# Reworked start-up of the first projection: split first loads, half-chunk x handoff, separate a_norm row, moved parameter DMAs, PE warm-up matmuls

A Trainium2 kernel in raw Bass, reviewed for correctness before it was run.

## The reference

~~~python
import jax, jax.numpy as jnp
from jax import lax
import numpy as np
D_MODEL = 2048
BATCH = 1
SEQ = 256
DEPTH = 2
N_A_LAYERS = max(1, DEPTH // 2)
N_B_LAYERS = DEPTH - N_A_LAYERS
D_SGU = D_MODEL
SGU_CHUNK = 128
SGU_GROUPS = 16
SGU_GROUP_DIM = D_SGU // SGU_GROUPS
HEAD_DIM = 128
N_HEADS = D_MODEL // HEAD_DIM
MOBA_BLOCK = 256
MOBA_TOPK = 3
Q_CHUNK = 8
D_FF = -(-8 * D_MODEL // (3 * 256)) * 256
EPS = 1e-6
kernel_name = "yoco_sgu_moba_hybrid"
def rms_norm(x, g):
    xf = x.astype(jnp.float32)
    y = xf * lax.rsqrt(jnp.mean(xf * xf, axis=-1, keepdims=True) + EPS)
    return (y * g.astype(jnp.float32)).astype(x.dtype)
def layer_norm(x, g, b):
    xf = x.astype(jnp.float32)
    mu = jnp.mean(xf, axis=-1, keepdims=True)
    var = jnp.mean(jnp.square(xf - mu), axis=-1, keepdims=True)
    y = (xf - mu) * lax.rsqrt(var + EPS)
    return (y * g.astype(jnp.float32) + b.astype(jnp.float32)).astype(x.dtype)
def swiglu_ffn(x, norm_g, w_gate, w_up, w_down):
    h = rms_norm(x, norm_g)
    return (jax.nn.silu(h @ w_gate) * (h @ w_up)) @ w_down
def chunked_sgu_mixer(x, norm_g, w_in, ln_g, ln_b, w_s, b_s, w_out):
    B, S, _ = x.shape
    n_chunks = S // SGU_CHUNK
    z = jax.nn.gelu(rms_norm(x, norm_g) @ w_in)
    u, v = jnp.split(z, 2, axis=-1)
    v = layer_norm(v, ln_g, ln_b)
    v = v.reshape(B, n_chunks, SGU_CHUNK, SGU_GROUPS, SGU_GROUP_DIM)
    causal = jnp.tril(jnp.ones((SGU_CHUNK, SGU_CHUNK), dtype=w_s.dtype))
    w = w_s * causal
    mixed = jnp.einsum('gts,bcsgd->bctgd', w, v) + b_s.T[None, None, :, :, None]
    gate = mixed.reshape(B, S, D_SGU)
    return (u * gate) @ w_out
def shared_kv(x, kv_norm, w_k, w_v, k_norm):
    B, S, _ = x.shape
    h = rms_norm(x, kv_norm)
    k = rms_norm((h @ w_k).reshape(B, S, N_HEADS, HEAD_DIM), k_norm).transpose(0, 2, 1, 3)
    v = (h @ w_v).reshape(B, S, N_HEADS, HEAD_DIM).transpose(0, 2, 1, 3)
    n_blocks = -(-S // MOBA_BLOCK)
    pad = n_blocks * MOBA_BLOCK - S
    k = jnp.pad(k, ((0, 0), (0, 0), (0, pad), (0, 0)))
    v = jnp.pad(v, ((0, 0), (0, 0), (0, pad), (0, 0)))
    k_blk = k.reshape(B, N_HEADS, n_blocks, MOBA_BLOCK, HEAD_DIM)
    v_blk = v.reshape(B, N_HEADS, n_blocks, MOBA_BLOCK, HEAD_DIM)
    k_mean = jnp.mean(k_blk.astype(jnp.float32), axis=3).astype(k_blk.dtype)
    return k_blk, v_blk, k_mean
def moba_attention(x, norm_g, w_q, q_norm, w_o, k_blk, v_blk, k_mean):
    B, S, _ = x.shape
    n_blocks = k_blk.shape[2]
    n_sel = min(MOBA_TOPK, n_blocks - 1)
    n_chunks = S // Q_CHUNK
    q = rms_norm((rms_norm(x, norm_g) @ w_q).reshape(B, S, N_HEADS, HEAD_DIM), q_norm)
    q = (q * (HEAD_DIM ** -0.5)).transpose(0, 2, 1, 3)
    q_c = q.reshape(B, N_HEADS, n_chunks, Q_CHUNK, HEAD_DIM).transpose(2, 0, 1, 3, 4)
    xs = (jnp.arange(n_chunks, dtype=jnp.int32), q_c)
    if n_sel > 0:
        q_block = jnp.arange(S) // MOBA_BLOCK
        gate = jnp.einsum('bhsd,bhnd->bhsn', q, k_mean).astype(jnp.float32)
        past = jnp.arange(n_blocks)[None, :] < q_block[:, None]
        gate = jnp.where(past, gate, -jnp.inf)
        top_val, top_idx = lax.top_k(gate, n_sel)
        valid = jnp.isfinite(top_val)
        to_chunks = lambda a: a.reshape(B, N_HEADS, n_chunks, Q_CHUNK, n_sel).transpose(2, 0, 1, 3, 4)
        xs = xs + (to_chunks(top_idx), to_chunks(valid))
    b_idx = jnp.arange(B)[:, None, None, None]
    h_idx = jnp.arange(N_HEADS)[None, :, None, None]
    def attend(args):
        c, qc = args[0], args[1]
        q_pos = c * Q_CHUNK + jnp.arange(Q_CHUNK)
        blk = (c * Q_CHUNK) // MOBA_BLOCK
        k_own = lax.dynamic_index_in_dim(k_blk, blk, axis=2, keepdims=False)
        v_own = lax.dynamic_index_in_dim(v_blk, blk, axis=2, keepdims=False)
        k_pos = blk * MOBA_BLOCK + jnp.arange(MOBA_BLOCK)
        s_own = jnp.einsum('bhqd,bhkd->bhqk', qc, k_own).astype(jnp.float32)
        s_own = jnp.where(k_pos[None, :] <= q_pos[:, None], s_own, -jnp.inf)
        if n_sel == 0:
            p = jax.nn.softmax(s_own, axis=-1).astype(qc.dtype)
            return jnp.einsum('bhqk,bhkd->bhqd', p, v_own)
        idx, ok = args[2], args[3]
        k_sel = k_blk[b_idx, h_idx, idx]
        v_sel = v_blk[b_idx, h_idx, idx]
        s_sel = jnp.einsum('bhqd,bhqnkd->bhqnk', qc, k_sel).astype(jnp.float32)
        s_sel = jnp.where(ok[..., None], s_sel, -jnp.inf)
        s_sel = s_sel.reshape(B, N_HEADS, Q_CHUNK, n_sel * MOBA_BLOCK)
        p = jax.nn.softmax(jnp.concatenate([s_own, s_sel], axis=-1), axis=-1).astype(qc.dtype)
        p_own = p[..., :MOBA_BLOCK]
        p_sel = p[..., MOBA_BLOCK:].reshape(B, N_HEADS, Q_CHUNK, n_sel, MOBA_BLOCK)
        return (jnp.einsum('bhqk,bhkd->bhqd', p_own, v_own)
                + jnp.einsum('bhqnk,bhqnkd->bhqd', p_sel, v_sel))
    out = lax.map(attend, xs)
    out = out.transpose(1, 0, 3, 2, 4).reshape(B, S, D_MODEL)
    return out @ w_o
def setup_inputs(seed: int = 0) -> dict:
    key = jax.random.key(seed)
    ks = iter(jax.random.split(key, 32))
    f32 = jnp.float32
    nrm = lambda shape, scale: jax.random.normal(next(ks), shape, f32) * scale
    gain = lambda shape: 1.0 + 0.02 * jax.random.normal(next(ks), shape, f32)
    return {
        "x": jax.random.normal(next(ks), (BATCH, SEQ, D_MODEL), f32),
        "a_norm": gain((N_A_LAYERS, D_MODEL)),
        "a_w_in": nrm((N_A_LAYERS, D_MODEL, 2 * D_SGU), D_MODEL ** -0.5),
        "a_ln_g": gain((N_A_LAYERS, D_SGU)),
        "a_ln_b": nrm((N_A_LAYERS, D_SGU), 0.02),
        "a_w_s": nrm((N_A_LAYERS, SGU_GROUPS, SGU_CHUNK, SGU_CHUNK), SGU_CHUNK ** -0.5),
        "a_b_s": gain((N_A_LAYERS, SGU_GROUPS, SGU_CHUNK)),
        "a_w_out": nrm((N_A_LAYERS, D_SGU, D_MODEL), D_SGU ** -0.5),
        "kv_norm": gain((D_MODEL,)),
        "w_k": nrm((D_MODEL, D_MODEL), D_MODEL ** -0.5),
        "w_v": nrm((D_MODEL, D_MODEL), D_MODEL ** -0.5),
        "k_norm": gain((HEAD_DIM,)),
        "b_norm": gain((N_B_LAYERS, D_MODEL)),
        "b_w_q": nrm((N_B_LAYERS, D_MODEL, D_MODEL), D_MODEL ** -0.5),
        "b_q_norm": gain((N_B_LAYERS, HEAD_DIM)),
        "b_w_o": nrm((N_B_LAYERS, D_MODEL, D_MODEL), D_MODEL ** -0.5),
        "ffn_norm": gain((DEPTH, D_MODEL)),
        "ffn_w_gate": nrm((DEPTH, D_MODEL, D_FF), D_MODEL ** -0.5),
        "ffn_w_up": nrm((DEPTH, D_MODEL, D_FF), D_MODEL ** -0.5),
        "ffn_w_down": nrm((DEPTH, D_FF, D_MODEL), D_FF ** -0.5),
    }
def reference(x, a_norm, a_w_in, a_ln_g, a_ln_b, a_w_s, a_b_s, a_w_out,
              kv_norm, w_k, w_v, k_norm, b_norm, b_w_q, b_q_norm, b_w_o,
              ffn_norm, ffn_w_gate, ffn_w_up, ffn_w_down):
    kv = None
    for layer in range(DEPTH):
        if layer < N_A_LAYERS:
            i = layer
            x = x + chunked_sgu_mixer(x, a_norm[i], a_w_in[i], a_ln_g[i], a_ln_b[i],
                                      a_w_s[i], a_b_s[i], a_w_out[i])
        else:
            if kv is None:
                kv = shared_kv(x, kv_norm, w_k, w_v, k_norm)
            i = layer - N_A_LAYERS
            x = x + moba_attention(x, b_norm[i], b_w_q[i], b_q_norm[i], b_w_o[i], *kv)
        x = x + swiglu_ffn(x, ffn_norm[layer], ffn_w_gate[layer], ffn_w_up[layer], ffn_w_down[layer])
    return x
_drawn_inputs = setup_inputs
def setup_inputs(seed=0):
    import zlib
    import numpy as np
    out = dict(_drawn_inputs(seed))
    spreads = {}
    factors = {'a_norm': 3.049,
     'a_ln_g': 7.11,
     'a_ln_b': 6.998,
     'a_b_s': 4.636,
     'kv_norm': 8.0,
     'k_norm': 8.0,
     'b_norm': 8.0,
     'b_q_norm': 8.0,
     'ffn_norm': 3.37}
    for name, (base, spread) in spreads.items():
        noise = np.random.default_rng([zlib.crc32(name.encode()), seed]).standard_normal(out[name].shape)
        drawn = base * np.exp(spread * noise) if base else spread * noise
        out[name] = __import__('jax').numpy.asarray(drawn.astype(out[name].dtype))
    for name, factor in factors.items():
        out[name] = (out[name] * factor).astype(out[name].dtype)
    return out
~~~

## The kernel before

This version passed the check below.

Parts that the change does not touch are left out, as marked.

~~~python
from contextlib import ExitStack
import concourse.bass as bass
from concourse import mybir
F32 = mybir.dt.float32
F32R = mybir.dt.float32r
ACT = mybir.ActivationFunctionType
ALU = mybir.AluOpType
AX_X = mybir.AxisListType.X
P = 128
CH = 512
HG = 2
RAW = 4
RING = 4
EPS = 1e-6
NEG = -1e30
LINE = 512
FIRST = 16512
SMALL = 1088
class Tally:
    def __init__(self, engine, sem):
        self.engine, self.sem = engine, sem
        self.base = self.n = self.per = 0
        self.i = None
    def inc(self, instruction):
        instruction.then_inc(self.sem, 1)
        self.n += 1
        return instruction
    def wait(self):
        count = self.base + self.n
        self.engine.wait_ge(self.sem, count if self.i is None else self.i * self.per + count)
# ... lines 31 to 36 left out
def yoco_kernel(nc, x, a_norm, a_w_in, a_ln_g, a_ln_b, a_w_s, a_b_s, a_w_out, kv_norm, w_k, w_v, k_norm,
                b_norm, b_w_q, b_q_norm, b_w_o, ffn_norm, ffn_w_gate, ffn_w_up, ffn_w_down, out):
    _, S, D = x.shape
    F = ffn_w_gate.shape[2]
    G = a_w_s.shape[1]
    TT = S // P
    KB = D // P
    FB = F // P
    NC = D // CH
    NF = F // CH
    HPC = CH // P
    assert TT == 2 and KB == 16 and NC == 4 and G == KB and HPC == 4 and k_norm.shape[0] == P
    assert a_w_s.shape[2] == P and FB % 4 == 0 and (2 * FB // HG) % RING == 0
    PHASES = [("v", NC, KB), ("u", NC, KB), ("wout", NC, KB), ("gu0", 2 * NF, KB), ("down0", NC, FB),
# ... lines 51 to 61 left out
    WO_FIRST = [(0, 0), (0, 1), (0, 2), (1, 0), (1, 1), (1, 2), (0, 3), (1, 3)]
# ... lines 63 to 74 left out
    with ExitStack() as ctx:
        def sb(name, shape, dt, scope=ctx):
            return scope.enter_context(nc.sbuf_tensor(name, shape, dt))
        def sem(name):
            return ctx.enter_context(nc.semaphore(name))
# ... lines 80 to 86 left out
        stage = sb("stage", [P, TT, CH], F32)
        ident = sb("ident", [P, P], F32)
        junk_b = sb("junk_b", [P, CH], mybir.dt.bfloat16)
        gains = sb("gains", [P, 6 * KB], F32)
        head_gain = sb("head_gain", [P, 2], F32)
        sums = sb("sums", [P, 4, TT, NC], F32)
        rstd = sb("rstd", [P, 4, TT], F32)
        power = sb("power", [P, 8], F32)
# ... lines 95 to 102 left out
        sb("edge_high", [P, (-SMALL % LINE) // 4], F32)
        A_NORM, KV_NORM, B_NORM, FFN0, FFN1, B_S = (n * KB for n in range(6))
        with ExitStack() as part:
            g_hi = sb("g_hi", [P, KB, S], F32R, part)
            g_lo = sb("g_lo", [P, KB, S], F32R, part)
            v_nat = sb("v_nat", [P, TT, D], F32, part)
            ln_gain = sb("ln_gain", [P, D], F32, part)
            ln_bias = sb("ln_bias", [P, D], F32, part)
            w_sT = sb("w_sT", [P, G, P], F32, part)
            u_nat = sb("u_nat", [P, TT, CH], F32, part)
        with ExitStack() as part:
            w_s_nat = sb("w_s_nat", [P, G, P], F32, part)
            junk_a = sb("junk_a", [P, D], F32, part)
            rows = sb("rows", [6 * KB, P], F32, part)
        with ExitStack() as part:
            h_hi = sb("h_hi", [P, FB, S], F32R, part)
            h_lo = sb("h_lo", [P, FB, S], F32R, part)
        with ExitStack() as part:
            o_hi = sb("o_hi", [P, KB, S], F32R, part)
            o_lo = sb("o_lo", [P, KB, S], F32R, part)
            val = sb("val", [P, TT, D], F32, part)
            k_nat = sb("k_nat", [P, TT, HPC, P], F32, part)
            q_nat = sb("q_nat", [P, TT, HPC, P], F32, part)
            kT = sb("kT", [P, HPC, S], F32, part)
            qT = sb("qT", [P, HPC, S], F32, part)
            sq_nat = sb("sq_nat", [P, TT, HPC, P], F32, part)
# ... lines 129 to 132 left out
        acc = [[ctx.enter_context(nc.psum_tensor(f"acc{s}_{t}", [P, CH], F32)) for t in range(TT)] for s in range(3)]
        tr = [ctx.enter_context(nc.psum_tensor(f"tr{j}", [P, CH], F32)) for j in range(2)]
        x_banks = [tr, acc[2], acc[1], tr]
        raw_landed = [sem(f"raw_landed{s}") for s in range(RAW)]
        hi_split = sem("hi_split")
        lo_split = sem("lo_split")
        w_used = sem("w_used")
        staged = sem("staged")
        transposed = sem("transposed")
        lhs_hi = sem("lhs_hi")
        lhs_lo = sem("lhs_lo")
        res_saved = sem("res_saved")
        x_landed = [sem(f"x_landed{c}") for c in range(NC)]
        rows_landed, ws_landed, ln_landed = sem("rows_landed"), sem("ws_landed"), sem("ln_landed")
        hgain_landed = sem("hgain_landed")
        ident_ready, mask_ready, ws_masked = sem("ident_ready"), sem("mask_ready"), sem("ws_masked")
        rows_transposed, gains_ready = sem("rows_transposed"), sem("gains_ready")
        sums_ready = sem("sums_ready")
        ms_ready = sem("ms_ready")
        rstd_ready = sem("rstd_ready")
        wsT_done, wsT_ready = sem("wsT_done"), sem("wsT_ready")
        v_ready, mv_ready, ln_rstd_ready, ln_done = sem("v_ready"), sem("mv_ready"), sem("ln_rstd_ready"), sem("ln_done")
        u_ready, mixed = sem("u_ready"), sem("mixed")
        silu_ready = sem("silu_ready")
        val_ready = sem("val_ready")
        kq_raw, kq_squared, kq_ss, kq_rs = sem("kq_raw"), sem("kq_squared"), sem("kq_ss"), sem("kq_rs")
        kq_normed, kq_transposed, kq_ready = sem("kq_normed"), sem("kq_transposed"), sem("kq_ready")
# ... lines 160 to 162 left out
        stored = sem("stored")
        block = ctx.enter_context(nc.Block())
        @block.sync
        def _(sp):
            def load(slot, src, prev_hg):
                if prev_hg is not None:
                    sp.wait_ge(lo_split, prev_hg)
                sp.dma_start(raw[:, slot, :, :], src).then_inc(raw_landed[slot], 16)
            def load_unit(w, col, hg0, after_down=False):
                for j in range(KB // 4):
                    back = 2 if after_down and j < 2 else 6
                    load(j, w[:, 4 * j:4 * j + 4, bass.ds(col, CH)], hg0 + 2 * j - back)
            for n, v in enumerate((a_norm[0, :], kv_norm, b_norm[0, :], ffn_norm[0, :], ffn_norm[1, :])):
                sp.dma_start(rows[n * KB:(n + 1) * KB, :], v.rearrange("(k p) -> k p", p=P)).then_inc(rows_landed, 16)
            sp.dma_start(rows[5 * KB:6 * KB, :], a_b_s[0, :, :]).then_inc(rows_landed, 16)
            def load_x(c):
                sp.dma_start(res[:, :, c * CH:(c + 1) * CH], x_tiles[:, :, c * CH:(c + 1) * CH])\
                    .then_inc(x_landed[c], 16)
            for j, chunks in enumerate(((0,), (1, 2), (3,), ())):
                for c in chunks:
                    load_x(c)
                load(j, w_in_v[:, 4 * j:4 * j + 4, 0:CH], None)
            with sp.Fori(1, NC) as i:
                load_unit(w_in_v, i * CH, i * 8)
            with sp.Fori(0, NC) as i:
                load_unit(w_in_u, i * CH, i * 8 + hg_before["u"])
            with sp.Fori(0, NC) as i:
                load_unit(w_out_k, i * CH, i * 8 + hg_before["wout"])
            def gate_up(layer):
                base = hg_before[f"gu{layer}"]
                with sp.Fori(0, NF) as i:
                    load_unit(w_gate_k[layer], i * CH, i * 16 + base)
                    load_unit(w_up_k[layer], i * CH, i * 16 + (base + 8))
            def down(layer):
                base = hg_before[f"down{layer}"]
                per = FB // 4
                for c0 in range(0, NC, 2):
                    for g in range(2 * per):
                        hg0 = base + c0 * FB // HG + 2 * g
                        back = 2 if g < 2 and c0 else 6
                        c = c0 + g // per
                        k = 4 * (g % per)
# ... lines 205 to 207 left out
            base = hg_before["qkv"]
            load_unit(w_v_k, 0, base, after_down=True)
            load_unit(w_k_k, 0, base + 8)
            load_unit(w_q_k, 0, base + 16)
            with sp.Fori(1, NC) as i:
                load_unit(w_v_k, i * CH, i * 24 + base)
                load_unit(w_k_k, i * CH, i * 24 + (base + 8))
                load_unit(w_q_k, i * CH, i * 24 + (base + 16))
            for n, (c, g) in enumerate(WO_FIRST):
                load(n % RAW, w_o_k[:, 4 * g:4 * g + 4, c * CH:(c + 1) * CH], hg_before["wo"] + 2 * n - 6)
            with sp.Fori(2, NC) as i:
                load_unit(w_o_k, i * CH, i * 8 + hg_before["wo"])
            gate_up(1)
            down(1)
            for c in range(NC):
                sp.wait_ge(staged, batches["out"] + c + 1 - NC)
                sp.dma_start(out_tiles[:, :, c * CH:(c + 1) * CH], res[:, :, c * CH:(c + 1) * CH])\
                    .then_inc(stored, 16)
            sp.wait_ge(stored, 16 * NC)
        @block.gpsimd
        def _(pool):
            step = Tally(pool, pool_step)
            step.inc(nc.gpsimd.memset(ident[:, :], 0.0))
            step.inc(nc.gpsimd.memset(power[:, :], -0.5))
            step.wait()
            nc.gpsimd.affine_select(out=ident[:, :], in_=ident[:, :], compare_op=ALU.not_equal, fill=1.0,
                                    base=0, pattern=[[-1, P]], channel_multiplier=1).then_inc(ident_ready, 1)
            pool.wait_ge(ws_landed, 16)
            nc.gpsimd.affine_select(out=w_s_nat[:, :, :], in_=w_s_nat[:, :, :], compare_op=ALU.is_ge, fill=0.0,
                                    base=0, pattern=[[0, G], [-1, P]], channel_multiplier=1).then_inc(ws_masked, 1)
            def inverse_root(dst, src, scale, eps, done):
                step.inc(nc.gpsimd.tensor_scalar(dst, src, scale, eps, ALU.mult, ALU.add))
                step.wait()
                nc.gpsimd.tensor_tensor(dst, dst, power[:, 0:dst.shape[1]], ALU.pow).then_inc(done, 1)
            def norm(n):
                pool.wait_ge(ms_ready, n + 1)
                inverse_root(rstd[:, n, :], rstd[:, n, :], 1.0 / D, EPS, rstd_ready)
            norm(0)
            pool.wait_ge(mv_ready, 1)
            inverse_root(ln_rstd[:, :], ln_mv[:, :, 1], 1.0, EPS, ln_rstd_ready)
            norm(1)
            norm(2)
            step.inc(nc.gpsimd.memset(mask[:, :, :], 0.0))
            step.wait()
            for n in (0, 2):
                nc.gpsimd.affine_select(out=mask[:, n, :], in_=mask[:, n, :], compare_op=ALU.is_ge, fill=NEG,
                                        base=0, pattern=[[-1, P]], channel_multiplier=1).then_inc(mask_ready, 1)
            def head_norms(i):
                for n, (scale, eps) in enumerate(((1.0 / P, EPS), (1.0, EPS * P))):
                    pool.wait_ge(kq_ss, i * 2 + (n + 1))
                    src = head_ss[:, n, :, :].rearrange("p t h -> p (t h)")
                    dst = head_rs[:, n, :, :].rearrange("p t h -> p (t h)")
                    inverse_root(dst, src, scale, eps, kq_rs)
            for i in range(NC):
                head_norms(i)
            norm(3)
        @block.scalar
        def _(act):
            step = Tally(act, act_step)
            slot_n = list(slot_before["v"])
            def split(m, j, slot_count=None, gain=None):
                raw_slot = j // 2 % RAW
                if j % 2 == 0:
                    act.wait_ge(raw_landed[raw_slot], slot_count)
                if not (isinstance(m, int) and m < RING):
                    act.wait_ge(w_used, m - (RING - 1))
                src = raw[:, raw_slot, (j % 2) * HG:(j % 2 + 1) * HG, :]
                dst = w_hi[:, j % RING, :, :]
                if gain is None:
                    nc.scalar.activation(dst, src, ACT.Copy).then_inc(hi_split, 1)
                    return
                for k in range(HG):
                    kb = HG * (j % (KB // HG)) + k
                    ins = nc.scalar.activation(dst[:, k, :], src[:, k, :], ACT.Copy,
                                               scale=gains[:, gain + kb:gain + kb + 1])
                ins.then_inc(hi_split, 1)
            def unit(m0, counts, hooks, j0=0, n=KB // HG, gain=None):
                for j in range(n):
                    split(m0 + j, j0 + j, counts[j // 2], gain)
# ... lines 287 to 294 left out
            def lhs_hi_part(b, hi, kb, gain=None, banks=tr):
                act.wait_ge(transposed, b + 1)
                for j in range(2):
                    if gain is None:
                        dst = hi[:, bass.ds(kb + 2 * j, 2), :].rearrange("p k s -> p (k s)")
                        ins = nc.scalar.activation(dst, banks[j][:, :], ACT.Copy)
                    else:
                        for k in range(2):
                            kk = kb + 2 * j + k
                            ins = nc.scalar.activation(hi[:, kk, :], banks[j][:, k * S:(k + 1) * S], ACT.Copy,
                                                       scale=gains[:, gain + kk:gain + kk + 1])
                ins.then_inc(lhs_hi, 1)
            def save_chunk(n, c, b):
                act.wait_ge(staged, b + 1 - NC)
                nc.scalar.activation(res[:, :, c * CH:(c + 1) * CH], stage[:, :, :], ACT.Copy)
                step.inc(nc.scalar.activation(junk_b[:, :], stage[:, 0, :], ACT.Square,
                                              accum_out=sums[:, n, 0, c:c + 1]))
                step.wait()
                nc.scalar.activation(junk_b[:, :], stage[:, 1, :], ACT.Square,
                                     accum_out=sums[:, n, 1, c:c + 1]).then_inc(res_saved, 1)
            act.dma_start(head_gain[:, 0:1], k_norm.rearrange("(p a) -> p a", a=1)).then_inc(hgain_landed, 16)
            act.dma_start(head_gain[:, 1:2], b_q_norm[0, :].rearrange("(p a) -> p a", a=1)).then_inc(hgain_landed, 16)
            act.wait_ge(rows_transposed, 1)
            nc.scalar.activation(gains[:, :], acc[0][0][:, 0:6 * KB], ACT.Copy).then_inc(gains_ready, 1)
            act.wait_ge(gains_ready, 1)
            def x_hi_part(c):
                lhs_hi_part(c, a_hi, HPC * c, A_NORM, x_banks[c])
            def read_v(c):
                act.wait_ge(w_used, hg_before["v"] + 8 * (c + 1))
                act.wait_ge(rstd_ready, 1)
                for t in range(TT):
                    ins = nc.scalar.activation(v_nat[:, t, c * CH:(c + 1) * CH], acc[c % 2][t][:, :],
                                               ACT.Gelu_apprx_tanh, scale=rstd[:, 0, t:t + 1])
                ins.then_inc(v_ready, 1)
            def x_squares():
                act.dma_start(w_s_nat[:, :, :], a_w_s[0, :, :, :].rearrange("g t s -> t g s")).then_inc(ws_landed, 16)
                act.dma_start(ln_gain[:, :], a_ln_g[0, :].partition_broadcast(P)).then_inc(ln_landed, 16)
                act.dma_start(ln_bias[:, :], a_ln_b[0, :].partition_broadcast(P)).then_inc(ln_landed, 16)
                for t in range(TT):
                    for c in range(NC):
                        act.wait_ge(x_landed[c], 16)
                    ins = nc.scalar.activation(junk_a[:, :], res[:, t, :], ACT.Square,
                                               accum_out=sums[:, 0, t, 0:1])
                    if t < TT - 1:
                        step.inc(ins)
                        step.wait()
                ins.then_inc(sums_ready, 1)
            x_hi_part(0)
            for c in range(NC):
                hooks = {3: [lambda c=c: read_v(c - 1)]} if c else {
                    0: [lambda: x_hi_part(1)], 1: [lambda: x_hi_part(2)], 2: [lambda: x_hi_part(3)], 3: [x_squares]}
                unit(hg_before["v"] + 8 * c, landed(NC, n=c), hooks)
            advance(NC)
            def take_wsT():
                act.wait_ge(wsT_done, 1)
                for n, bank in enumerate((tr[0], tr[1], acc[2][0], acc[2][1])):
                    ins = nc.scalar.activation(w_sT[:, 4 * n:4 * n + 4, :].rearrange("p g s -> p (g s)"),
                                               bank[:, :], ACT.Copy)
                ins.then_inc(wsT_ready, 1)
            def read_u(c):
                act.wait_ge(w_used, hg_before["u"] + 8 * (c + 1))
                if c:
                    act.wait_ge(staged, c)
                for t in range(TT):
                    ins = nc.scalar.activation(u_nat[:, t, :], acc[c % 2][t][:, :],
                                               ACT.Gelu_apprx_tanh, scale=rstd[:, 0, t:t + 1])
                ins.then_inc(u_ready, 1)
            for c in range(NC):
                hooks = {3: [lambda c=c: read_u(c - 1)] if c else [lambda: read_v(NC - 1), take_wsT]}
                if c:
                    hooks[7] = [lambda c=c: lhs_hi_part(batches["gated"] + c - 1, g_hi, HPC * (c - 1))]
                unit(hg_before["u"] + 8 * c, landed(NC, n=c), hooks)
            advance(NC)
            for c in range(NC):
                hooks = {3: [lambda c=c: save_chunk(1, c - 1, batches["x1"] + c - 1) if c else read_u(NC - 1)],
                         7: [lambda c=c: lhs_hi_part(batches["x1"] + c - 1, a_hi, HPC * (c - 1), FFN0) if c
                             else lhs_hi_part(batches["gated"] + NC - 1, g_hi, HPC * (NC - 1))]}
                unit(hg_before["wout"] + 8 * c, landed(NC, n=c), hooks)
# ... lines 373 to 505 left out
        def _(dve):
            step = Tally(dve, dve_step)
            def split(m, j, gain=None):
                dve.wait_ge(hi_split, m + 1)
                src = raw[:, j // 2 % RAW, (j % 2) * HG:(j % 2 + 1) * HG, :]
                hi, lo = w_hi[:, j % RING, :, :].bitcast(F32), w_lo[:, j % RING, :, :]
                if gain is None:
                    nc.vector.tensor_tensor(lo, src, hi, ALU.subtract).then_inc(lo_split, 1)
                    return
                for k in range(HG):
# ... lines 516 to 519 left out
                ins.then_inc(lo_split, 1)
            def unit(m0, hooks, j0=0, n=KB // HG, gain=None):
                for j in range(n):
                    split(m0 + j, j0 + j, gain)
                    for work in hooks.get(j, ()):
                        work()
            def lhs_lo_part(b, hi, lo, kb, gain=None, banks=tr):
                dve.wait_ge(lhs_hi, b + 1)
                for j in range(2):
                    if gain is None:
# ... lines 530 to 532 left out
                    else:
                        for k in range(2):
                            kk = kb + 2 * j + k
                            ins = nc.vector.scalar_tensor_tensor(
                                out=lo[:, kk, :], in0=banks[j][:, k * S:(k + 1) * S],
                                scalar=gains[:, gain + kk:gain + kk + 1], in1=hi[:, kk, :].bitcast(F32),
                                op0=ALU.mult, op1=ALU.subtract)
                ins.then_inc(lhs_lo, 1)
            def add_residual(phase, n_hg, c, b, saved, in_place=False, done=None):
                dve.wait_ge(w_used, hg_before[phase] + (done or n_hg * (c + 1)))
                if not in_place:
                    dve.wait_ge(transposed, b)
                    if saved:
                        dve.wait_ge(res_saved, saved)
                for t in range(TT):
                    old = res[:, t, c * CH:(c + 1) * CH]
# ... lines 549 to 551 left out
            def total_squares(n, saved):
                dve.wait_ge(res_saved, saved)
                nc.vector.tensor_reduce(rstd[:, n, :], sums[:, n, :, :], AX_X, ALU.add).then_inc(ms_ready, 1)
            dve.wait_ge(gains_ready, 1)
            def x_lo_part(c):
                lhs_lo_part(c, a_hi, a_lo, HPC * c, A_NORM, x_banks[c])
            def x_squares():
                dve.wait_ge(sums_ready, 1)
                nc.vector.tensor_copy(rstd[:, 0, :], sums[:, 0, :, 0]).then_inc(ms_ready, 1)
            def v_stats(c):
                dve.wait_ge(v_ready, c + 1)
                for t in range(TT):
                    step.inc(nc.vector.bn_stats(ln_stats[:, t, c, :], v_nat[:, t, c * CH:(c + 1) * CH]))
                if c == NC - 1:
                    step.wait()
                    for t in range(TT):
                        ins = nc.vector.bn_aggr(ln_mv[:, t, :], ln_stats[:, t, :, :].rearrange("p c s -> p (c s)"))
                    ins.then_inc(mv_ready, 1)
            def layer_norm(c):
                dve.wait_ge(ln_rstd_ready, 1)
                dve.wait_ge(ln_landed, 32)
                part = slice(c * CH, (c + 1) * CH)
                for t in range(TT):
                    step.inc(nc.vector.tensor_scalar(v_nat[:, t, part], v_nat[:, t, part], ln_mv[:, t, 0:1],
                                                     ln_rstd[:, t:t + 1], ALU.subtract, ALU.mult))
                step.wait()
                for t in range(TT):
                    step.inc(nc.vector.tensor_tensor(v_nat[:, t, part], v_nat[:, t, part], ln_gain[:, part], ALU.mult))
                step.wait()
                for t in range(TT):
                    ins = nc.vector.tensor_tensor(v_nat[:, t, part], v_nat[:, t, part], ln_bias[:, part], ALU.add)
                ins.then_inc(ln_done, 1)
            def gate(c):
                dve.wait_ge(mixed, c + 1)
                dve.wait_ge(u_ready, c + 1)
                dve.wait_ge(transposed, batches["gated"] + c)
                for t in range(TT):
                    for g in range(HPC):
                        cols = slice(g * P, (g + 1) * P)
                        col = B_S + HPC * c + g
                        ins = nc.vector.scalar_tensor_tensor(
                            out=stage[:, t, cols], in0=tr[t][:, cols], scalar=gains[:, col:col + 1],
                            in1=u_nat[:, t, cols], op0=ALU.add, op1=ALU.mult)
                ins.then_inc(staged, 1)
            x_lo_part(0)
            for c in range(NC):
                hooks = {5: [lambda c=c: v_stats(c - 1)]} if c else {
                    0: [lambda: x_lo_part(1)], 1: [lambda: x_lo_part(2)], 2: [lambda: x_lo_part(3)], 4: [x_squares]}
                unit(hg_before["v"] + 8 * c, hooks)
            for c in range(NC):
                if c == 0:
                    hooks = {5: [lambda: v_stats(NC - 1)], 7: [lambda: layer_norm(0)]}
                else:
                    hooks = {5: [lambda c=c: layer_norm(c)],
                             7: [lambda c=c: gate(c - 1),
                                 lambda c=c: lhs_lo_part(batches["gated"] + c - 1, g_hi, g_lo, HPC * (c - 1))]}
                unit(hg_before["u"] + 8 * c, hooks)
            for c in range(NC):
                if c == 0:
                    hooks = {7: [lambda: gate(NC - 1),
                                 lambda: lhs_lo_part(batches["gated"] + NC - 1, g_hi, g_lo, HPC * (NC - 1))]}
                else:
                    hooks = {3: [lambda c=c: add_residual("wout", 8, c - 1, batches["x1"] + c - 1, c - 1)],
                             7: [lambda c=c: lhs_lo_part(batches["x1"] + c - 1, a_hi, a_lo, HPC * (c - 1), FFN0)]}
                unit(hg_before["wout"] + 8 * c, hooks)
            def gate_up(layer, norm, first_hooks):
                base, b0 = hg_before[f"gu{layer}"], batches[f"h{layer}"]
                def hidden(i, u_end):
                    dve.wait_ge(w_used, u_end)
                    dve.wait_ge(silu_ready, i + (NF * layer + 1))
                    for t in range(TT):
                        ins = nc.vector.scalar_tensor_tensor(
                            out=stage[:, t, :], in0=acc[1][t][:, :], scalar=rstd[:, norm, t:t + 1],
                            in1=stage[:, t, :], op0=ALU.mult, op1=ALU.mult)
                    ins.then_inc(staged, 1)
                def body(i, first):
# ... lines 628 to 657 left out
            def square_sums(i, n):
                dve.wait_ge(kq_squared, i * 2 + (n + 1))
                nc.vector.tensor_reduce(head_ss[:, n, :, :], sq_nat[:, :, :, :], AX_X, ALU.add).then_inc(kq_ss, 1)
            def norm_heads(i, n):
                dve.wait_ge(kq_rs, i * 2 + (n + 1))
                nat = (k_nat, q_nat)[n][:, :, :, :].rearrange("p t h d -> p (t h) d")
                rs = head_rs[:, n, :, :].rearrange("p t (h a) -> p (t h) a", a=1).to_broadcast([P, TT * HPC, P])
                nc.vector.tensor_tensor(nat, nat, rs, ALU.mult).then_inc(kq_normed, 1)
            def maxima(i, h):
                dve.wait_ge(scored, i * HPC + (h + 1))
                step.inc(nc.vector.tensor_tensor(score[:, :, :].rearrange("p n s -> p (n s)"), tr[0][:, 0:3 * P],
                                                 mask[:, :, :].rearrange("p n s -> p (n s)"), ALU.add))
                step.wait()
                for t, (a, b) in enumerate(((0, 1), (1, 3))):
                    ins = nc.vector.tensor_reduce(neg_max[:, t:t + 1], score[:, a:b, :].rearrange("p n s -> p (n s)"),
                                                  AX_X, ALU.max, negate=True)
                ins.then_inc(maxed, 1)
            def head_output(i, h):
                dve.wait_ge(exped, i * HPC + (h + 1))
                step.inc(nc.vector.reciprocal(row_inv[:, :], row_sum[:, :]))
                step.wait()
                dve.wait_ge(pv_done, i * HPC + (h + 1))
                if h == 0:
                    dve.wait_ge(transposed, i + batches["o"])
                    dve.wait_ge(res_saved, 2 * NC)
                for t in range(TT):
                    ins = nc.vector.tensor_scalar(stage[:, t, h * P:(h + 1) * P], tr[1][:, t * P:(t + 1) * P],
# ... lines 685 to 708 left out
            qkv_body(0, True)
            dve.wait_ge(mask_ready, 2)
            with dve.Fori(1, NC) as i:
                step.enter(i, 2 * HPC, first=1)
# ... lines 713 to 735 left out
        def _(pe):
            def half_group(m, hi, lo, s, j, slot, n):
                pe.wait_ge(lo_split, m + 1)
                for k in range(HG):
                    kb = HG * j + k
                    for t in range(TT):
                        tok = slice(t * P, (t + 1) * P)
                        nc.tensor.matmul(acc[s][t][:, :], hi[:, kb, tok], w_hi[:, slot, k, :],
                                         start=kb == 0, stop=False)
                        nc.tensor.matmul(acc[s][t][:, :], hi[:, kb, tok], w_lo[:, slot, k, :],
                                         start=False, stop=False)
                        ins = nc.tensor.matmul(acc[s][t][:, :], lo[:, kb, tok], w_hi[:, slot, k, :],
                                               start=False, stop=kb == HG * n - 1)
                ins.then_inc(w_used, 1)
            def unit(m0, hi, lo, s, hooks={}, lhs_waits={}, j0=0, n=KB // HG):
                for j in range(n):
                    if j in lhs_waits:
                        pe.wait_ge(lhs_lo, lhs_waits[j])
                    half_group(m0 + j, hi, lo, s, j, (j0 + j) % RING, n)
                    for work in hooks.get(j, ()):
                        work()
            def transpose_batch(b, src=None, banks=tr):
                if src is None:
                    pe.wait_ge(staged, b + 1 - NC)
                    pe.wait_ge(lhs_lo, b)
                for j in range(2):
                    for k in range(2):
                        for t in range(TT):
                            blk = slice((2 * j + k) * P, (2 * j + k + 1) * P)
                            from_ = stage[:, t, blk] if src is None else src[:, t, blk]
                            ins = nc.tensor.transpose(banks[j][:, k * S + t * P:k * S + (t + 1) * P], from_, ident[:, :])
                ins.then_inc(transposed, 1)
            pe.wait_ge(ident_ready, 1)
            pe.wait_ge(rows_landed, 6 * 16)
            nc.tensor.transpose(acc[0][0][:, 0:6 * KB], rows[:, :], ident[0:6 * KB, 0:6 * KB]).then_inc(rows_transposed, 1)
            def transpose_x(c):
                pe.wait_ge(x_landed[c], 16)
                if c == NC - 1:
                    pe.wait_ge(lhs_lo, 1)
                transpose_batch(c, res[:, :, c * CH:(c + 1) * CH], x_banks[c])
            for c in range(NC - 1):
                transpose_x(c)
            pe.wait_ge(gains_ready, 1)
            unit(hg_before["v"], a_hi, a_lo, 0,
                 {0: [lambda: transpose_x(NC - 1)]},
                 {0: 1, 2: 2, 4: 3, 6: 4})
            unit(hg_before["v"] + 8, a_hi, a_lo, 1)
            with pe.Fori(1, NC // 2) as i:
                for s in range(2):
                    pe.wait_ge(v_ready, i * 2 + (s - 1))
                    unit(i * 16 + (hg_before["v"] + 8 * s), a_hi, a_lo, s)
            pe.wait_ge(ws_masked, 1)
            for n, bank in enumerate((tr[0], tr[1], acc[2][0], acc[2][1])):
                for g in range(4):
                    ins = nc.tensor.transpose(bank[:, g * P:(g + 1) * P], w_s_nat[:, 4 * n + g, :], ident[:, :])
            ins.then_inc(wsT_done, 1)
            def mix(c):
                pe.wait_ge(ln_done, c + 1)
                if c == 0:
                    pe.wait_ge(wsT_ready, 1)
                pe.wait_ge(lhs_lo, batches["gated"] + c)
                for t in range(TT):
                    for g in range(HPC):
                        gg = HPC * c + g
                        ins = nc.tensor.matmul(tr[t][:, g * P:(g + 1) * P], w_sT[:, gg, :],
                                               v_nat[:, t, gg * P:(gg + 1) * P], start=True, stop=True)
                ins.then_inc(mixed, 1)
            def gated_hooks(c):
                return {3: [lambda: mix(c)], 4 if c == NC - 1 else 5: [lambda: transpose_batch(batches["gated"] + c)]}
            for c in range(NC):
                if c < 2:
                    pe.wait_ge(v_ready, NC - 1 + c)
                else:
                    pe.wait_ge(u_ready, c - 1)
                unit(hg_before["u"] + 8 * c, a_hi, a_lo, c % 2, gated_hooks(c - 1) if c else {})
            last = batches["gated"] + NC - 1
            pe.wait_ge(u_ready, NC - 1)
# ... lines 813 to 842 left out
            def transpose_heads(i, n):
                pe.wait_ge(kq_normed, i * 2 + (n + 1))
                if n == 0:
                    pe.wait_ge(lhs_lo, i + batches["o"])
                else:
                    pe.wait_ge(kq_ready, i * 2 + 1)
# ... lines 849 to 854 left out
            def scores(i, h):
# ... lines 856 to 860 left out
                nc.tensor.matmul(tr[0][:, P:3 * P], qT[:, h, P:2 * P], kT[:, h, 0:2 * P],
                                 start=True, stop=True).then_inc(scored, 1)
            def transpose_probs(i, h):
                pe.wait_ge(exped, i * HPC + (h + 1))
# ... lines 865 to 869 left out
            def values(i, h):
# ... lines 871 to 875 left out
                nc.tensor.matmul(tr[1][:, P:2 * P], probT[:, 1, :], v[0], start=True, stop=False)
                nc.tensor.matmul(tr[1][:, P:2 * P], probT[:, 2, :], v[1], start=False, stop=True).then_inc(pv_done, 1)
            def attention_hooks(i):
                hooks = {3: [lambda: transpose_heads(i, 0)], 5: [lambda: transpose_heads(i, 1)]}
# ... lines 880 to 907 left out
            hooks[11].append(lambda: transpose_batch(batches["o"] + g))
            pe.wait_ge(lhs_lo, batches["o"] + g)
            pe.wait_ge(val_ready, NC)
            pe.wait_ge(kq_raw, 2 * NC - 1)
            for n, (c, kg) in enumerate(WO_FIRST):
                if kg == 3 and c == 0:
                    pe.wait_ge(lhs_lo, batches["o"] + NC)
                for j in range(2):
                    half_group(hg_before["wo"] + 2 * n + j, o_hi, o_lo, c, 2 * kg + j, (2 * n + j) % RING, KB // HG)
# ... lines 917 to 926 left out
_INS = ["x", "a_norm", "a_w_in", "a_ln_g", "a_ln_b", "a_w_s", "a_b_s", "a_w_out", "kv_norm", "w_k", "w_v", "k_norm",
        "b_norm", "b_w_q", "b_q_norm", "b_w_o", "ffn_norm", "ffn_w_gate", "ffn_w_up", "ffn_w_down"]
def kernel(**inputs):
# ... lines 930 to 935 left out
    for name in _INS:
        a = _np.ascontiguousarray(inputs[name])
        arrays[f"in_{name}_dram"] = a
        args.append(nc.dram_tensor(f"in_{name}_dram", a.shape, _mybir.dt.from_np(a.dtype), kind="ExternalInput").ap())
    shape = tuple(inputs["x"].shape)
    args.append(nc.dram_tensor("out_0_dram", shape, _mybir.dt.float32, kind="ExternalOutput").ap())
# ... lines 942 to 945 left out
~~~

## The change

The change shortens the time before the first real matmul. It loads `a_norm` and the first half of weight slot 0 on their own, hands over the first x chunk in two halves, and interleaves the other x transposes with the first unit's half groups. The remaining gains are transposed later into `acc[2][0]`. The sums of squares move to the second column chunk, the `w_s` and layer-norm parameter loads move to the GPSIMD queue, and dummy identity matmuls keep the PE busy while it waits.

~~~diff
--- before.py
+++ after.py
@@ -112,9 +112,10 @@
             u_nat = sb("u_nat", [P, TT, CH], F32, part)
         with ExitStack() as part:
             w_s_nat = sb("w_s_nat", [P, G, P], F32, part)
             junk_a = sb("junk_a", [P, D], F32, part)
-            rows = sb("rows", [6 * KB, P], F32, part)
+            rows = sb("rows", [5 * KB, P], F32, part)
+            a_row = sb("a_row", [KB, P], F32, part)
         with ExitStack() as part:
             h_hi = sb("h_hi", [P, FB, S], F32R, part)
             h_lo = sb("h_lo", [P, FB, S], F32R, part)
         with ExitStack() as part:
@@ -143,8 +144,10 @@
         lhs_lo = sem("lhs_lo")
         res_saved = sem("res_saved")
         x_landed = [sem(f"x_landed{c}") for c in range(NC)]
         rows_landed, ws_landed, ln_landed = sem("rows_landed"), sem("ws_landed"), sem("ln_landed")
+        a_row_landed, first_landed = sem("a_row_landed"), sem("first_landed")
+        x0_transposed, x0_hi, x0_lo = sem("x0_transposed"), sem("x0_hi"), sem("x0_lo")
         hgain_landed = sem("hgain_landed")
         ident_ready, mask_ready, ws_masked = sem("ident_ready"), sem("mask_ready"), sem("ws_masked")
         rows_transposed, gains_ready = sem("rows_transposed"), sem("gains_ready")
         sums_ready = sem("sums_ready")
@@ -171,17 +174,17 @@
             def load_unit(w, col, hg0, after_down=False):
                 for j in range(KB // 4):
                     back = 2 if after_down and j < 2 else 6
                     load(j, w[:, 4 * j:4 * j + 4, bass.ds(col, CH)], hg0 + 2 * j - back)
-            for n, v in enumerate((a_norm[0, :], kv_norm, b_norm[0, :], ffn_norm[0, :], ffn_norm[1, :])):
-                sp.dma_start(rows[n * KB:(n + 1) * KB, :], v.rearrange("(k p) -> k p", p=P)).then_inc(rows_landed, 16)
-            sp.dma_start(rows[5 * KB:6 * KB, :], a_b_s[0, :, :]).then_inc(rows_landed, 16)
+            sp.dma_start(a_row[:, :], a_norm[0, :].rearrange("(k p) -> k p", p=P)).then_inc(a_row_landed, 16)
             def load_x(c):
                 sp.dma_start(res[:, :, c * CH:(c + 1) * CH], x_tiles[:, :, c * CH:(c + 1) * CH])\
                     .then_inc(x_landed[c], 16)
-            for j, chunks in enumerate(((0,), (1, 2), (3,), ())):
-                for c in chunks:
-                    load_x(c)
+            load_x(0)
+            sp.dma_start(raw[:, 0, 0:HG, :], w_in_v[:, 0:HG, 0:CH]).then_inc(first_landed, 16)
+            sp.dma_start(raw[:, 0, HG:2 * HG, :], w_in_v[:, HG:2 * HG, 0:CH]).then_inc(raw_landed[0], 16)
+            for j in range(1, NC):
+                load_x(j)
                 load(j, w_in_v[:, 4 * j:4 * j + 4, 0:CH], None)
             with sp.Fori(1, NC) as i:
                 load_unit(w_in_v, i * CH, i * 8)
             with sp.Fori(0, NC) as i:
@@ -231,19 +234,22 @@
             step.inc(nc.gpsimd.memset(power[:, :], -0.5))
             step.wait()
             nc.gpsimd.affine_select(out=ident[:, :], in_=ident[:, :], compare_op=ALU.not_equal, fill=1.0,
                                     base=0, pattern=[[-1, P]], channel_multiplier=1).then_inc(ident_ready, 1)
-            pool.wait_ge(ws_landed, 16)
-            nc.gpsimd.affine_select(out=w_s_nat[:, :, :], in_=w_s_nat[:, :, :], compare_op=ALU.is_ge, fill=0.0,
-                                    base=0, pattern=[[0, G], [-1, P]], channel_multiplier=1).then_inc(ws_masked, 1)
             def inverse_root(dst, src, scale, eps, done):
                 step.inc(nc.gpsimd.tensor_scalar(dst, src, scale, eps, ALU.mult, ALU.add))
                 step.wait()
                 nc.gpsimd.tensor_tensor(dst, dst, power[:, 0:dst.shape[1]], ALU.pow).then_inc(done, 1)
             def norm(n):
                 pool.wait_ge(ms_ready, n + 1)
                 inverse_root(rstd[:, n, :], rstd[:, n, :], 1.0 / D, EPS, rstd_ready)
             norm(0)
+            pool.dma_start(w_s_nat[:, :, :], a_w_s[0, :, :, :].rearrange("g t s -> t g s")).then_inc(ws_landed, 16)
+            pool.dma_start(ln_gain[:, :], a_ln_g[0, :].partition_broadcast(P)).then_inc(ln_landed, 16)
+            pool.dma_start(ln_bias[:, :], a_ln_b[0, :].partition_broadcast(P)).then_inc(ln_landed, 16)
+            pool.wait_ge(ws_landed, 16)
+            nc.gpsimd.affine_select(out=w_s_nat[:, :, :], in_=w_s_nat[:, :, :], compare_op=ALU.is_ge, fill=0.0,
+                                    base=0, pattern=[[0, G], [-1, P]], channel_multiplier=1).then_inc(ws_masked, 1)
             pool.wait_ge(mv_ready, 1)
             inverse_root(ln_rstd[:, :], ln_mv[:, :, 1], 1.0, EPS, ln_rstd_ready)
             norm(1)
             norm(2)
@@ -266,9 +272,11 @@
             step = Tally(act, act_step)
             slot_n = list(slot_before["v"])
             def split(m, j, slot_count=None, gain=None):
                 raw_slot = j // 2 % RAW
-                if j % 2 == 0:
+                if isinstance(m, int) and m == 0:
+                    act.wait_ge(first_landed, 16)
+                elif j % 2 == 0 or isinstance(m, int) and m == 1:
                     act.wait_ge(raw_landed[raw_slot], slot_count)
                 if not (isinstance(m, int) and m < RING):
                     act.wait_ge(w_used, m - (RING - 1))
                 src = raw[:, raw_slot, (j % 2) * HG:(j % 2 + 1) * HG, :]
@@ -311,13 +319,26 @@
                                               accum_out=sums[:, n, 0, c:c + 1]))
                 step.wait()
                 nc.scalar.activation(junk_b[:, :], stage[:, 1, :], ACT.Square,
                                      accum_out=sums[:, n, 1, c:c + 1]).then_inc(res_saved, 1)
+            for n, v in enumerate((kv_norm, b_norm[0, :], ffn_norm[0, :], ffn_norm[1, :])):
+                act.dma_start(rows[n * KB:(n + 1) * KB, :], v.rearrange("(k p) -> k p", p=P)).then_inc(rows_landed, 16)
+            act.dma_start(rows[4 * KB:5 * KB, :], a_b_s[0, :, :]).then_inc(rows_landed, 16)
             act.dma_start(head_gain[:, 0:1], k_norm.rearrange("(p a) -> p a", a=1)).then_inc(hgain_landed, 16)
             act.dma_start(head_gain[:, 1:2], b_q_norm[0, :].rearrange("(p a) -> p a", a=1)).then_inc(hgain_landed, 16)
             act.wait_ge(rows_transposed, 1)
-            nc.scalar.activation(gains[:, :], acc[0][0][:, 0:6 * KB], ACT.Copy).then_inc(gains_ready, 1)
+            nc.scalar.activation(gains[:, 0:KB], acc[0][0][:, 0:KB], ACT.Copy).then_inc(gains_ready, 1)
             act.wait_ge(gains_ready, 1)
+            def other_gains():
+                act.wait_ge(rows_transposed, 2)
+                nc.scalar.activation(gains[:, KB:6 * KB], acc[2][0][:, 0:5 * KB], ACT.Copy).then_inc(gains_ready, 1)
+            def x0_hi_half(j):
+                act.wait_ge(x0_transposed if j == 0 else transposed, 1)
+                for k in range(2):
+                    kk = 2 * j + k
+                    ins = nc.scalar.activation(a_hi[:, kk, :], x_banks[0][j][:, k * S:(k + 1) * S], ACT.Copy,
+                                               scale=gains[:, A_NORM + kk:A_NORM + kk + 1])
+                ins.then_inc(x0_hi if j == 0 else lhs_hi, 1)
             def x_hi_part(c):
                 lhs_hi_part(c, a_hi, HPC * c, A_NORM, x_banks[c])
             def read_v(c):
                 act.wait_ge(w_used, hg_before["v"] + 8 * (c + 1))
@@ -325,25 +346,29 @@
                 for t in range(TT):
                     ins = nc.scalar.activation(v_nat[:, t, c * CH:(c + 1) * CH], acc[c % 2][t][:, :],
                                                ACT.Gelu_apprx_tanh, scale=rstd[:, 0, t:t + 1])
                 ins.then_inc(v_ready, 1)
-            def x_squares():
-                act.dma_start(w_s_nat[:, :, :], a_w_s[0, :, :, :].rearrange("g t s -> t g s")).then_inc(ws_landed, 16)
-                act.dma_start(ln_gain[:, :], a_ln_g[0, :].partition_broadcast(P)).then_inc(ln_landed, 16)
-                act.dma_start(ln_bias[:, :], a_ln_b[0, :].partition_broadcast(P)).then_inc(ln_landed, 16)
-                for t in range(TT):
+            def x_squares(t):
+                if t:
+                    step.wait()
+                else:
                     for c in range(NC):
                         act.wait_ge(x_landed[c], 16)
-                    ins = nc.scalar.activation(junk_a[:, :], res[:, t, :], ACT.Square,
-                                               accum_out=sums[:, 0, t, 0:1])
-                    if t < TT - 1:
-                        step.inc(ins)
-                        step.wait()
-                ins.then_inc(sums_ready, 1)
-            x_hi_part(0)
+                ins = nc.scalar.activation(junk_a[:, :], res[:, t, :], ACT.Square, accum_out=sums[:, 0, t, 0:1])
+                if t < TT - 1:
+                    step.inc(ins)
+                else:
+                    ins.then_inc(sums_ready, 1)
+            x0_hi_half(0)
             for c in range(NC):
-                hooks = {3: [lambda c=c: read_v(c - 1)]} if c else {
-                    0: [lambda: x_hi_part(1)], 1: [lambda: x_hi_part(2)], 2: [lambda: x_hi_part(3)], 3: [x_squares]}
+                if c == 0:
+                    hooks = {0: [lambda: x0_hi_half(1)], 1: [lambda: x_hi_part(1)], 3: [lambda: x_hi_part(2)],
+                             5: [lambda: x_hi_part(3)]}
+                elif c == 1:
+                    hooks = {0: [lambda: x_squares(0)], 2: [lambda: x_squares(1)], 4: [lambda: read_v(0)],
+                             6: [other_gains]}
+                else:
+                    hooks = {3: [lambda c=c: read_v(c - 1)]}
                 unit(hg_before["v"] + 8 * c, landed(NC, n=c), hooks)
             advance(NC)
             def take_wsT():
                 act.wait_ge(wsT_done, 1)
@@ -592,13 +617,28 @@
                         ins = nc.vector.scalar_tensor_tensor(
                             out=stage[:, t, cols], in0=tr[t][:, cols], scalar=gains[:, col:col + 1],
                             in1=u_nat[:, t, cols], op0=ALU.add, op1=ALU.mult)
                 ins.then_inc(staged, 1)
-            x_lo_part(0)
+            def x0_lo_half(j):
+                dve.wait_ge(x0_hi if j == 0 else lhs_hi, 1)
+                for k in range(2):
+                    kk = 2 * j + k
+                    ins = nc.vector.scalar_tensor_tensor(
+                        out=a_lo[:, kk, :], in0=x_banks[0][j][:, k * S:(k + 1) * S],
+                        scalar=gains[:, A_NORM + kk:A_NORM + kk + 1], in1=a_hi[:, kk, :].bitcast(F32),
+                        op0=ALU.mult, op1=ALU.subtract)
+                ins.then_inc(x0_lo if j == 0 else lhs_lo, 1)
+            x0_lo_half(0)
             for c in range(NC):
-                hooks = {5: [lambda c=c: v_stats(c - 1)]} if c else {
-                    0: [lambda: x_lo_part(1)], 1: [lambda: x_lo_part(2)], 2: [lambda: x_lo_part(3)], 4: [x_squares]}
+                if c == 0:
+                    hooks = {0: [lambda: x0_lo_half(1)], 1: [lambda: x_lo_part(1)], 3: [lambda: x_lo_part(2)],
+                             5: [lambda: x_lo_part(3)]}
+                elif c == 1:
+                    hooks = {3: [x_squares], 6: [lambda: v_stats(0)]}
+                else:
+                    hooks = {5: [lambda c=c: v_stats(c - 1)]}
                 unit(hg_before["v"] + 8 * c, hooks)
+            dve.wait_ge(gains_ready, 2)
             for c in range(NC):
                 if c == 0:
                     hooks = {5: [lambda: v_stats(NC - 1)], 7: [lambda: layer_norm(0)]}
                 else:
@@ -765,27 +805,44 @@
                             from_ = stage[:, t, blk] if src is None else src[:, t, blk]
                             ins = nc.tensor.transpose(banks[j][:, k * S + t * P:k * S + (t + 1) * P], from_, ident[:, :])
                 ins.then_inc(transposed, 1)
             pe.wait_ge(ident_ready, 1)
-            pe.wait_ge(rows_landed, 6 * 16)
-            nc.tensor.transpose(acc[0][0][:, 0:6 * KB], rows[:, :], ident[0:6 * KB, 0:6 * KB]).then_inc(rows_transposed, 1)
+            for n in range(4):
+                nc.tensor.matmul(acc[0][1][:, 0:P], ident[:, :], ident[:, :], start=True, stop=True)
+            pe.wait_ge(a_row_landed, 16)
+            nc.tensor.transpose(acc[0][0][:, 0:KB], a_row[:, :], ident[0:KB, 0:KB]).then_inc(rows_transposed, 1)
+            for n in range(6):
+                nc.tensor.matmul(acc[0][1][:, 0:P], ident[:, :], ident[:, :], start=True, stop=True)
             def transpose_x(c):
                 pe.wait_ge(x_landed[c], 16)
                 if c == NC - 1:
                     pe.wait_ge(lhs_lo, 1)
                 transpose_batch(c, res[:, :, c * CH:(c + 1) * CH], x_banks[c])
-            for c in range(NC - 1):
-                transpose_x(c)
+            def other_rows():
+                pe.wait_ge(rows_landed, 5 * 16)
+                nc.tensor.transpose(acc[2][0][:, 0:5 * KB], rows[:, :], ident[0:5 * KB, 0:5 * KB])\
+                    .then_inc(rows_transposed, 1)
+            pe.wait_ge(x_landed[0], 16)
+            for j in range(2):
+                for k in range(2):
+                    for t in range(TT):
+                        ins = nc.tensor.transpose(x_banks[0][j][:, k * S + t * P:k * S + (t + 1) * P],
+                                                  res[:, t, (2 * j + k) * P:(2 * j + k + 1) * P], ident[:, :])
+                ins.then_inc(x0_transposed if j == 0 else transposed, 1)
+            for n in range(4):
+                nc.tensor.matmul(acc[0][1][:, 0:P], ident[:, :], ident[:, :], start=True, stop=True)
             pe.wait_ge(gains_ready, 1)
+            pe.wait_ge(x0_lo, 1)
             unit(hg_before["v"], a_hi, a_lo, 0,
-                 {0: [lambda: transpose_x(NC - 1)]},
-                 {0: 1, 2: 2, 4: 3, 6: 4})
-            unit(hg_before["v"] + 8, a_hi, a_lo, 1)
+                 {0: [lambda: transpose_x(1)], 2: [lambda: transpose_x(2)], 4: [lambda: transpose_x(3)]},
+                 {1: 1, 2: 2, 4: 3, 6: 4})
+            unit(hg_before["v"] + 8, a_hi, a_lo, 1, {1: [other_rows]})
             with pe.Fori(1, NC // 2) as i:
                 for s in range(2):
                     pe.wait_ge(v_ready, i * 2 + (s - 1))
                     unit(i * 16 + (hg_before["v"] + 8 * s), a_hi, a_lo, s)
             pe.wait_ge(ws_masked, 1)
+            pe.wait_ge(gains_ready, 2)
             for n, bank in enumerate((tr[0], tr[1], acc[2][0], acc[2][1])):
                 for g in range(4):
                     ins = nc.tensor.transpose(bank[:, g * P:(g + 1) * P], w_s_nat[:, 4 * n + g, :], ident[:, :])
             ins.then_inc(wsT_done, 1)
~~~

## The check

The check is the build for the chip, then a run in the instruction-level simulator with its race detector on. The run must end, and the outputs must be finite and agree with the reference within bounds. The ways it can end:

A. it passes
B. a data race: two accesses to the same memory (SBUF, PSUM or DRAM) that nothing orders, a PSUM bank conflict among them
C. a semaphore race: a wait that different increments can meet, or an increment or clear that is not ordered with a wait and can change what the wait sees
D. deadlock or hang: instructions wait on each other for ever, whether the build finds the cycle, the simulator stops, or the run times out
E. NaN or inf turns up in an output or on the way
F. wrong values: finite, but they differ from the reference by more than the check allows
G. a read of memory that was never written or still holds another tile's data, or an access out of bounds
H. the build refuses the kernel: no space, an operand or instruction that the hardware rules do not allow, or a check of the builder such as low-precision accumulation
I. the chip stops the program with an error

## The review, before the run

**Weight slot 0.** Two DMAs now fill it. The first half increments `first_landed` and the second increments `raw_landed[0]`, so that count still rises by 16 per unit. `split` waits `first_landed` for m=0 and `raw_landed[0]` ≥ 16 for m=1. At m=8 it needs 32, which the next load supplies. The reload waits `lo_split` ≥ 2, after both halves are consumed. DVE is ordered by `hi_split`.

**x chunk 0.** PE writes `tr[0]` and signals `x0_transposed`, then writes `tr[1]` and signals `transposed`=1. ACT and DVE take each half in turn through `x0_hi`/`x0_lo` and `lhs_hi`/`lhs_lo`. `transposed`, `lhs_hi` and `lhs_lo` still receive one increment for chunk 0, so all later batch numbers hold. Half group 0 needs kb 0 and 1 (`pe.wait_ge(x0_lo, 1)`). The map `{1: 1, 2: 2, 4: 3, 6: 4}` covers kb 2–3, 4–7, 8–11 and 12–15.

**Deadlock in the first unit.**
- ACT order: half 0, split 0, half 1, split 1, part 1, splits 2–3, part 2, splits 4–5, part 3, splits 6–7. DVE mirrors it.
- Part 1 needs `transposed` 2, issued after half group 0, which needs only split 0.
- Part 2 needs 3, issued after half group 2, which needs split 2 and part 1.
- Part 3 needs 4, issued after half group 4, which needs split 4 and part 2.
- Ring waits `w_used` ≥ m−3 reach only 4 by m=7. No cycle.

**Second unit.**
- ACT squares follow splits 8 and 10. DVE copies after split 11, Pool runs `norm(0)`, and ACT's `read_v(0)` follows split 12.
- DVE reaches `x_squares` needing only hi splits through 12, issued before `read_v(0)`. `v_stats(0)` follows DVE split 14; ACT split 14 comes after `read_v(0)`.
- `other_gains` needs `rows_transposed` 2, issued after half group 9. ACT split 14 already needs `w_used` 11.
- The squares share one `step` increment and wait (count 1), which orders the reuse of `junk_a`.

**PSUM banks.**
- Dummy matmuls use `acc[0][1]` while ACT reads `acc[0][0]` or `tr`: different banks. The unit's `start=kb == 0` overwrites them.
- The unit writes `acc[0][0]` only after `gains_ready` 1.
- `transpose_x(3)` reuses `tr` after `lhs_lo` ≥ 1. In-order DVE has then read both halves.
- Unit 1 uses `acc[1]` after `lhs_lo` ≥ 3. `other_rows` uses `acc[2][0]` after `lhs_lo` ≥ 2. The `w_s` transposes reuse that bank after the new `pe.wait_ge(gains_ready, 2)`.

**Gains layout.** `a_row` fills columns 0–15. The five `rows` groups fill 16–95 in the order KV, B, FFN0, FFN1, B_S, matching the offsets. No column is left unwritten. The transposes are 16×128 and 80×128 with matching identity slices.

**Aliasing.** `rows` and `a_row` sit at bytes 16384–17407 of the shared part, under the start of `g_lo`. DVE first writes `g_lo` in the u phase, after `dve.wait_ge(gains_ready, 2)`, so both the row DMAs and the PE reads are ordered. `w_s_nat` lies under `g_hi`, written by ACT only after `wsT_done`.

**Pool.** The DMAs follow `norm(0)`, which depends only on the second unit. `ws_landed` 16 precedes the mask, and `ln_landed` gets 32 for its wait. Nothing earlier uses those destinations. `FIRST = 16512` is consistent with the 16 KiB descriptor scratch that the Trainium skill's SBUF page lists. The `w_s` source is 2048 runs of 512 bytes, a modest descriptor count.

**Least trusted place.** ACT writes `gains[:, KB:6 * KB]` and later reads FFN0 columns as `scale` without waiting on its own `gains_ready` 2. The Trainium skill's VectorE page warns that a same-engine read-after-write needs a semaphore, with a ScalarE example. A chain supplies it: `gains_ready` 2 → PE → `wsT_done` → ACT's `take_wsT`, well before the wout phase. A happens-before detector accepts that.

**Numerics.** Same operations and operands; only order changed.

Chances: A 0.91, B 0.03, C 0.01, D 0.02, E 0.003, F 0.007, G 0.005, H 0.01, I 0.005.

Forecast: A

## The result

The version passed the check. It also gave the right result on a Trainium2 chip.

## Which parts matter

Each of these was run through the same check:

- the change without its part at lines 235 to 270 (from `pool.wait_ge(ws_landed, 16)`) of the kernel before: deadlocked ("DeadlockException: Deadlock detected! / simulate(): machine quiescent with 65 timeline(s) still parked — deadlock: /   core 0 I-2430: parked on SemWait { wait: SyncWait { sync_type: semaphore, id: 104, ant_name: Some("hi_split"), wait_mode: sem_ge_imm, wait_value: Some(14), wait_reg: None }, receive_overhead_ns: 7 }")
- the change without its part at lines 329 to 601 (from `def x_squares():`) of the kernel before: deadlocked ("DeadlockException: Deadlock detected! / simulate(): machine quiescent with 31 timeline(s) still parked — deadlock: /   core 0 I-2396: parked on SemWait { wait: SyncWait { sync_type: semaphore, id: 109, ant_name: Some("lhs_hi"), wait_mode: sem_ge_imm, wait_value: Some(2), wait_reg: None }, receive_overhead_ns: 7 }")
- the change without its part at lines 769 to 788 (from `pe.wait_ge(rows_landed, 6 * 16)`) of the kernel before: was refused by the build ("AssertionError: matmul contraction dimension (K) mismatch: lhsT has 80, rhs has 96 /   line 982, in kernel: yoco_kernel(nc, *args) /   line 775, in yoco_kernel: @block.tensor")

## Why

The change holds because each handoff it split gained its own signal and wait, each one it moved kept a wait that can be met, and every engine's order was adjusted to match.

**First x chunk.** PE signals `x0_transposed` after `tr[0]` and `transposed` after `tr[1]`. ACT and DVE follow with `x0_hi`/`lhs_hi` and `x0_lo`/`lhs_lo`. PE reads kb 0 and 1 only after `pe.wait_ge(x0_lo, 1)`, and later blocks by the map `{1: 1, 2: 2, 4: 3, 6: 4}`. Chunk 0 still adds one to each old counter, so later batch numbers stay right.

The run without the ACT and DVE part shows how tightly this is coupled.
- On PE, `pe.wait_ge(x0_lo, 1)` precedes the first unit, and `transpose_x(1)` follows half group 0 inside it.
- On ACT, the old order is `x_hi_part(0)`, split 0, `x_hi_part(1)`. On DVE it is `x_lo_part(0)`, split 0, `x_lo_part(1)`.
- Nothing raises `x0_lo` in that variant, so PE never transposes chunk 1. ACT's `x_hi_part(1)` then waits for `transposed` 2, and DVE waits for `lhs_hi` 2, the wait in the message.

The hook spacing matters too. PE transposes chunk 2 after half group 2, which needs split 2. ACT therefore places `x_hi_part(2)` after split 3. The old place, after split 1, would wait for a transpose that needs a later split: a deadlock even with `x0_lo` signalled (not run).

**Squares, rstd and the `w_s` load.** ACT runs the squares after splits 8 and 10, and `read_v(0)` after split 12. DVE's `x_squares` follows its split 11. Pool then runs `norm(0)`, with the DMAs and the `ws_landed` wait behind it.

The run without the Pool part restores `pool.wait_ge(ws_landed, 16)` ahead of `norm(0)` and removes the only DMAs that raise that semaphore, since ACT no longer issues them. Pool never reaches `norm(0)`, ACT stops in `read_v(0)` after 13 hi splits, and DVE's split 13 waits for `hi_split` 14. The message names exactly that value.

**Row buffers.** `rows` now has 5·16 = 80 partitions. PE uses `ident[0:5 * KB, 0:5 * KB]` and waits for `5 * 16`. With the old PE part the build refused the 80 against 96 contraction. The two copies fill `gains` columns 0–15 and 16–95 in the order of the offsets.

**Bank reuse.** The late gains sit in `acc[2][0]`, which chunk 1 left after `lhs_lo` 2. PE's new `pe.wait_ge(gains_ready, 2)` orders the `w_s` transposes after ACT's copy of them. DVE's `dve.wait_ge(gains_ready, 2)` orders the `B_S` columns and the reuse of the row bytes under `g_lo`. The dummy matmuls write `acc[0][1]`, and the unit's `start=kb == 0` overwrites them.

**First weight slot.** Split 0 waits for `first_landed`, split 1 for `raw_landed[0]`, and the reload waits for `lo_split` 2. With no wait in split 0 for either half's DMA, nothing would order it against its DMA (not run).

**Not settled.** The part left out from line 235 to 270 also holds the `first_landed` line, which no run removes alone. No run removes either `gains_ready` 2 wait alone. The two deadlock messages name one parked wait each; the chains behind them come from the code, with the ACT hook call after each split partly in lines left out. No timing is shown, so the speed gain is open.

## On a chip

A simulator pass is not a run on the chip, where the Trainium skill's VectorE page reports, for example, stale same-engine reads when no semaphore separates two consecutive instructions. Here the result states that the chip also gave the right answer. Whether the dummy matmuls or the earlier loads save any time is shown by nothing above.

## The review in hindsight

The forecast was right. The deciding step was the order trace of the first two units: "Part 2 needs 3, issued after half group 2, which needs split 2 and part 1", together with the placement of `read_v(0)` behind the squares. The two deadlocked runs break links next to these: the `x0_lo` handoff that half group 0 and so part 1 rest on, seen at `lhs_hi` 2, and Pool's `norm(0)` between the squares and `read_v(0)`, seen at `hi_split` 14.

The review also matched the 80-row transpose to its identity slice, the point on which the third run was refused, and closed the bank reuse of `acc[2][0]` by the new wait.

One wording is loose. "needing only hi splits through 12" should be a count of 12, that is splits 0 to 11, since DVE's `x_squares` runs after its split 11. The conclusion is unaffected because split 12 also precedes `read_v(0)`. The place given the least trust, the `gains` read on ACT, was closed by a real chain through `wsT_done`, but no run tests it alone.

## What to carry to other kernels

When a producer step moves to another engine, or one handoff is split in two, list every wait on the old and new semaphores and check that each still has an increment that can be reached. Two of the runs with a part left out deadlocked because a wait stayed while its only increment was gone. Where two engines interleave hooks with numbered steps, check that each hook's wait is met by work that needs only earlier steps. When a buffer changes its row count, change the identity slice of its transpose too; the build refused 80 against 96.
